# A change to a kernel

A Trainium2 kernel in Tile for eight cores. Each change is traced through the code before it is run; then its result is given, and at the end why.

## The inputs

From the reference program:

~~~python
D_MODEL = 1024
BATCH = 1
SEQ = 512
DEPTH = 2
GRID_W = 64
CTX_LEN = 256
N_MIXERS = 2
N_CONV_LAYERS = (DEPTH + 1) // 2
N_NA_LAYERS = DEPTH // 2
CONV_WIDTH = 31
NA_HEADS = 16
NA_HEAD_DIM = D_MODEL // NA_HEADS
NA_KH = 8
NA_KW = 16
NA_KB_W = 2 * NA_KW
NA_NCB = GRID_W // NA_KW
D_FF = ((8 * D_MODEL // 3 + 127) // 128) * 128
FFN_CONV_WIDTH = 3
N_MOD = 6
RMS_EPS = 1e-6
LN_EPS = 1e-5
NEG_INF = -1e30
kernel_name = 'hybrid_conv_natten_dit_block'
_drawn_inputs = setup_float32
def setup_float32(seed: int = 0) -> dict:
    key = jax.random.key(0)
    ks = iter(jax.random.split(key, 32))
    D, F = D_MODEL, D_FF
    def nrm(shape, s):
        return jax.random.normal(next(ks), shape, jnp.float32) * s
    def gain(shape):
        return 1.0 + nrm(shape, 0.05)
    return {
        'x': nrm((BATCH, SEQ, D), 1.0),
        'c': nrm((BATCH, D), 1.0),
        'ctx': nrm((BATCH, CTX_LEN, D), 1.0),
        'c_ctx': nrm((D,), 1.0),
        'mod_w': nrm((DEPTH, D, N_MOD * D), 0.5 * D ** -0.5),
        'mod_b': nrm((DEPTH, N_MOD * D), 0.02),
        'mix_pre_g': gain((DEPTH, D)),
        'mix_post_g': gain((DEPTH, D)),
        'ffn_pre_g': gain((DEPTH, D)),
        'ffn_post_g': gain((DEPTH, D)),
        'cv_w_pw1': nrm((N_CONV_LAYERS, D, 2 * D), D ** -0.5),
        'cv_b_pw1': nrm((N_CONV_LAYERS, 2 * D), 0.02),
        'cv_w_dw': nrm((N_CONV_LAYERS, CONV_WIDTH, D), CONV_WIDTH ** -0.5),
        'cv_b_dw': nrm((N_CONV_LAYERS, D), 0.02),
        'cv_ln_g': gain((N_CONV_LAYERS, D)),
        'cv_ln_b': nrm((N_CONV_LAYERS, D), 0.02),
        'cv_w_pw2': nrm((N_CONV_LAYERS, D, D), D ** -0.5),
        'cv_b_pw2': nrm((N_CONV_LAYERS, D), 0.02),
        'na_w_qkv': nrm((N_NA_LAYERS, D, 3 * D), D ** -0.5),
        'na_w_o': nrm((N_NA_LAYERS, D, D), D ** -0.5),
        'na_rpb': nrm((N_NA_LAYERS, NA_HEADS, 2 * NA_KH - 1, 2 * NA_KW - 1), 0.5),
        'ffn_w_up': nrm((DEPTH, D, 2 * F), D ** -0.5),
        'ffn_w_dw': nrm((DEPTH, FFN_CONV_WIDTH, F), FFN_CONV_WIDTH ** -0.5),
        'ffn_b_dw': nrm((DEPTH, F), 0.02),
        'ffn_w_down': nrm((DEPTH, F, D), F ** -0.5),
    }
def setup_float32(seed=0):
    import zlib
    import numpy as np
    out = dict(_drawn_inputs(seed))
    spreads = {}
    factors = {'mix_pre_g': 2.71,
     'mix_post_g': 2.726,
     'ffn_post_g': 2.815,
     'cv_b_pw1': 8.0,
     'cv_b_dw': 3.941,
     'cv_ln_g': 2.868,
     'cv_ln_b': 7.479,
     'cv_b_pw2': 4.441,
     'ffn_b_dw': 7.896}
    for name, (base, spread) in spreads.items():
        noise = np.random.default_rng([zlib.crc32(name.encode()), seed]).standard_normal(out[name].shape)
        drawn = base * np.exp(spread * noise) if base else spread * noise
        out[name] = jnp.asarray(drawn.astype(out[name].dtype))
    for name, factor in factors.items():
        out[name] = (out[name] * factor).astype(out[name].dtype)
    return out
def setup_inputs():
    return {k: jnp.asarray(v).astype(jnp.bfloat16) for k, v in setup_float32(0).items()}
~~~

## The kernel

This version passes the check below. Lines that stand in the diff are not repeated here, as marked.

~~~python
import numpy as np
import ml_dtypes
from concourse import mybir
from concourse.masks import make_identity
import concourse.bass as bass
BF = mybir.dt.bfloat16
F32 = mybir.dt.float32
A = mybir.AluOpType
AF = mybir.ActivationFunctionType
AX = mybir.AxisListType
G8 = [list(range(8))]
ALL = ("core_a", "core_b", "hbm")
KT = 8
def input_shard_spec():
    return {
        "x": (None, ALL, None),
        "ctx": (None, ALL, None),
        "cv_w_dw": (None, None, ALL),
        "cv_b_dw": (None, ALL),
        "ffn_w_dw": (None, None, ALL),
        "ffn_b_dw": (None, ALL),
        "ffn_w_down": (None, ALL, None),
        "na_rpb": (None, ALL, None, None),
    }
class St:
    def __init__(self, name, n, cond):
        self.name, self.n, self.N, self.c = name, n, 8 * n, cond
def kernel(tc, ins, outs):
    nc = tc.nc
    out = outs[0]
    ins = {k: v[:] for k, v in ins.items()}
    V, S, PE, GP, SP = nc.vector, nc.scalar, nc.tensor, nc.gpsimd, nc.sync
    lat, ctx = St("l", 64, 0), St("c", 32, 1)
    streams = (lat, ctx)
    anti_np = np.ascontiguousarray(np.eye(128, dtype=ml_dtypes.bfloat16)[::-1])
    mask = np.zeros((128, 3, 8, 32), np.float32)
    for v, (q0, ks) in enumerate([(0, 0), (16, 8), (48, 32)]):
        for p in range(128):
            qc = q0 + 15 - (p % 16)
            c0 = min(max(qc - 8, 0), 48)
            for j in range(32):
                if not (c0 <= ks + j < c0 + 16):
                    mask[p, v, :, j] = -1e30
    consts_np = np.concatenate([anti_np, mask.reshape(128, 768).astype(ml_dtypes.bfloat16)], axis=1)
    consts_d = nc.inline_tensor(consts_np, name="consts_tab")
    with (
        tc.sbuf_pool(name="sb", bufs=1) as sb,
        tc.psum_pool(name="mm", bufs=5) as pmm,
# ... lines 49 to 54 stand in the diff
        def W(name, shape, dt=BF, tag=None, bufs=1):
            return wk.tile(shape, dt, name=name, tag=tag or name, bufs=bufs)
        def mm_ps(dt=F32):
            return pmm.tile([128, 512], dt, name="mmps", tag="mm")
        def sm_ps(dt=F32):
            return psm.tile([128, 512 if dt == F32 else 1024], dt, name="smps", tag="sm")
        pid = SP.partition_id()
        identt = T("identt", [128, 128])
        make_identity(nc, identt[:])
        ident = identt[:]
        mod_w = ins["mod_w"]
        w1d = ins["cv_w_pw1"][0]
        def kp(ap):
# ... lines 68 to 76 stand in the diff
        xt = T("xt", [96, 1024])
        SP.dma_start(xt[0:64], ins["x"][0])
# ... lines 79 to 101 stand in the diff
            return r.unsqueeze(1).to_broadcast([128, 8, n])
        def mean_sq(st, sq):
            ps = sm_ps()
            for k in range(KT):
                PE.matmul(ps[:, 0:st.n], lhsT=ones[:], rhs=sq[:, k], start=(k == 0), stop=(k == KT - 1))
# ... lines 107 to 120 stand in the diff
            shared[name] = t
            return t
        m0a = D("m0a", [128, 8, 2 * 2], F32)
        m0b = D("m0b", [128, 8, 4 * 2], F32)
        m1 = D("m1", [128, 8, 6 * 2], F32)
        for st in streams:
            st.xg = D("xg" + st.name, [128, 8, 8 * st.n])
            st.vg = D("vg" + st.name, [128, 8, st.n])
            st.ag = [[D(f"ag{l}{st.name}{h}", [128, 8, 4 * st.n]) for h in range(2)] for l in range(2)]
            st.nch = 4 if st is lat else 2
            st.rs = [[D(f"rs0{st.name}{i}", [128, 8, 8 // st.nch * st.n]) for i in range(st.nch)]]
        lat.ag.append([D(f"ag2l{h}", [128, 8, 256]) for h in range(2)])
        lat.rs.append([D(f"rs1l{i}", [128, 8, 128]) for i in range(4)])
        og = D("og", [128, 8, 64])
        fin = D("fin", [128, 8, 512])
        with tc.collective(replica_groups=G8, shared_outs=[t[:] for t in shared.values()], sems=len(shared)) as cc:
            sems = dict(zip(shared, cc.sems))
            def allgather(name, src):
                d = shared[name]
                inc = cc.remote_dma_broadcast_einops(d[:], src, remote_sem=sems[name], repeat="R p f -> S p R f")
                cc.wait_inc(sems[name], inc, acquire=[d[:]])
            def alltoall(name, src):
                d = shared[name]
                inc = cc.remote_dma_broadcast_einops(d[:], src, remote_sem=sems[name], rearrange="R p S f -> S p R f")
# ... lines 145 to 159 stand in the diff
            xv = xT_ps[:, 0:768].rearrange("p (k t) -> p k t", k=8)
            lat.x = T("xl", [128, 8, 64], F32)
            ctx.x = T("xc", [128, 8, 32], F32)
            V.tensor_copy(lat.x[:], xv[:, :, 0:64])
            V.tensor_copy(ctx.x[:], xv[:, :, 64:96])
            v2T_ps = sm_ps(BF)
            PE.transpose(v2T_ps[:, 0:44], v2[:], ident[0:44, 0:44])
            v2T = T("v2T", [128, 44], F32)
            V.tensor_copy(v2T[:], v2T_ps[:, 0:44])
            def mods(w, ntile, mb, dst):
                ps = sm_ps()
                for j in range(ntile):
                    for k in range(KT):
                        PE.matmul(ps[:, 2 * j:2 * j + 2], lhsT=w[:, k, j * 128:(j + 1) * 128], rhs=cs[:, k],
                                  start=(k == 0), stop=(k == KT - 1))
                mo = T("mo" + dst, [128, ntile, 2], F32)
                V.tensor_tensor(mo[:], ps[:, 0:2 * ntile].rearrange("p (j c) -> p j c", c=2),
                                mb.unsqueeze(2).to_broadcast([128, ntile, 2]), op=A.add)
# ... lines 178 to 188 stand in the diff
            for t in range(31):
                V.tensor_scalar(dg[:, t], ident, v2T[:, 12 + t:13 + t], None, op0=A.mult)
            def mcol(m, i, c):
                return m[:].rearrange("p r (j c) -> p (r j) c", c=2)[:, 8 * i:8 * i + 8, c]
            sh1 = T("sh1", [128, 8, 2])
            V.tensor_copy(sh1[:], m0a[:].rearrange("p r (j c) -> p (r j) c", c=2)[:, 0:8])
            b1 = T("b1", [128, 2, 2], F32)
            ps = sm_ps()
            for h in range(2):
                for k in range(KT):
                    PE.matmul(ps[:, 2 * h:2 * h + 2], lhsT=w1[:, k, h * 128:(h + 1) * 128], rhs=sh1[:, k],
                              start=(k == 0), stop=(k == KT - 1))
            V.tensor_tensor(b1[:], ps[:, 0:4].rearrange("p (h c) -> p h c", c=2),
                            v2T[:, 2:4].unsqueeze(2).to_broadcast([128, 2, 2]), op=A.add)
            for st in streams:
                st.g1 = T("g1" + st.name, [128, 8], F32)
                V.scalar_tensor_tensor(st.g1[:], mcol(m0a, 1, st.c), 1.0, v2T[:, 4:12], op0=A.add, op1=A.mult)
                st.w1 = T("w1" + st.name, [128, 8, 256])
                for k in range(KT):
                    V.tensor_scalar(st.w1[:, k], w1[:, k], st.g1[:, k:k + 1], None, op0=A.mult)
            for st in streams:
                N, n = st.N, st.n
                pa, pg = mm_ps(), mm_ps()
                for h, p in ((1, pg), (0, pa)):
                    for k in range(KT):
                        st.first = PE.matmul(p[:, 0:N], lhsT=st.w1[:, k, h * 128:(h + 1) * 128],
                                  rhs=st.xg[:].rearrange("p r (k t) -> p r k t", k=8)[:, :, k],
                                  start=(k == 0), stop=(k == KT - 1))
                sg = W("sg" + st.name, [128, N], BF)
                S.activation(sg[:], pg[:, 0:N], AF.Sigmoid, bias=b1[:, 1, st.c:st.c + 1], scale=1.0)
                st.u = T("u" + st.name, [128, N + 30])
# ... lines 220 to 245 stand in the diff
                for t in range(31):
                    PE.matmul(pc[:, 0:N], lhsT=dg[:, t], rhs=st.u[:, t:t + N], start=(t == 0), stop=(t == 30))
                st.v = T("v" + st.name, [128, 8, n])
# ... lines 249 to 283 stand in the diff
            rp = T("rp", [30, 64])
            V.memset(rp[:], 0.0)
            SP.dma_start(rp[:, 16:47], ins["na_rpb"][0].rearrange("h a b -> (h a) b"))
            rscr = drp.tile([2, 15, 64], BF, name="rscr")
            SP.dma_start(rscr[:].rearrange("h a b -> (h a) b"), rp[:])
            wide = T("wide", [128, 2, 8, 48])
            base = rscr[:]
            for h in range(2):
                for r in range(8):
# ... lines 293 to 303 stand in the diff
                    V.scalar_tensor_tensor(t[:], mcol(m, i, st.c), 1.0, vec(gi, l), op0=A.add, op1=A.mult)
# ... lines 305 to 325 stand in the diff
                    st.sent = V.tensor_tensor(a[:, kk], t[:, kk], sh[:, kk].unsqueeze(2).to_broadcast([128, 4, n]), op=A.add)
                    allgather(name + str(h), a[:, kk].rearrange("p k t -> p (k t)"))
            def kview(agt):
                vs = [a[:].rearrange("p r (k t) -> p r k t", k=4) for a in agt]
                return [vs[k // 4][:, :, k % 4] for k in range(KT)]
            def ffn(st, l, agt, rst):
# ... lines 332 to 361 stand in the diff
                    for mi in range(cpm):
                        m = c * cpm + mi
                        pd = mm_ps()
                        for j, (h, w) in enumerate(hs):
                            PE.matmul(pd[:, 0:N], lhsT=wdn[l][0:w, j, m * 128:(m + 1) * 128], rhs=h[0:w], start=(j == 0), stop=(j == 2))
                        pdv = pd[:, 0:N].rearrange("p (r t) -> p r t", r=8)
                        if mi % 2:
                            V.tensor_copy(snd[:, :, mi], pdv)
                        else:
                            S.activation(snd[:, :, mi], pdv, AF.Copy)
                    alltoall(rst[c], snd[:].rearrange("p r m t -> p r (m t)"))
# ... lines 373 to 383 stand in the diff
                st.gpost2 = coef(0, 3, "gpo2", st, m0b, 3, False)
                st.sh2 = mcol(m0b, 1, st.c)
# ... lines 386 to 392 stand in the diff
                ms_ps = mean_sq(st, sq)
                m2 = W("m2" + st.name, [128, n], F32)
                V.tensor_tensor(m2[:], mu[:], mu[:], op=A.mult)
                V.tensor_tensor(m2[:], ms_ps, m2[:], op=A.subtract)
# ... lines 397 to 432 stand in the diff
            sh2 = mcol(m1, 3, 0)
            al = kview(lat.ag[1])
            ac_ = kview(ctx.ag[1])
            att = T("att", [128, 4096], tag="xgl")
            qz = att[:, 0:1024].rearrange("p (h f) -> p h f", h=2)
            V.memset(qz[64:128, 0], 0.0)
            V.memset(qz[0:64, 1], 0.0)
            kT_ = att[:, 1024:1536]
            kc = att[:, 1536:1792]
            vl = att[:, 2048:3072].rearrange("p (a b) -> p a b", a=8)
            vc = att[:, 1792:2048].rearrange("p (a b) -> p a b", a=2)
            def proj(o, src, N):
                p = mm_ps()
                for k in range(KT):
                    PE.matmul(p[:, 0:N], lhsT=wqkv[:, k, o * 128:(o + 1) * 128], rhs=src[k], start=(k == 0), stop=(k == KT - 1))
                return p
            def blk(ap):
                return ap.rearrange("p (r b c) -> p b r c", b=4, c=16)
            p = proj(0, al, 512)
            V.tensor_scalar(qz[0:64, 0].rearrange("p (b r c) -> p b r c", b=4, r=8), blk(p[0:64]), 0.125, None, op0=A.mult)
# ... lines 453 to 459 stand in the diff
            for n4 in range(4):
                src = pv[:, :, kst[n4]:kst[n4] + 32]
                if n4 % 2:
# ... lines 463 to 522 stand in the diff
            V.tensor_copy(xb[:], lat.x[:])
            xo_ps = sm_ps(BF)
            for k in range(KT):
                hp = slice(64 * (k // 4), 64 * (k // 4) + 64)
                PE.transpose(xo_ps[hp, (k % 4) * 128:(k % 4 + 1) * 128], xb[:, k], ident)
            xo = T("xo", [128, 512])
            V.tensor_copy(xo[:], xo_ps[:, 0:512])
            allgather("fin", xo[:])
            ov = out[0].rearrange("(r t) (h d) -> h t r d", r=8, h=2)
            for h in range(2):
                SP.dma_start(ov[h], fin[64 * h:64 * h + 64])
~~~

## The check

Each version is built for the chip and then run in the instruction-level simulator with its race detector on. The run must end, and the outputs must be finite and agree with the reference within bounds. A version can fail by a data race, a semaphore race, a deadlock, NaN or inf, wrong values, a read of memory that it has not written, or a refusal by the build. The simulator fills memory that was never written with NaN and refuses most reads of bytes that still belong to an earlier tile. Tile gives a tile its slot at its first write; tiles of one tag take their slots in the order in which the code first writes them, while other ready work may be reordered; a deadlock over slots is found when the kernel is built. The race detector takes semaphore waits and drains, with what follows from them, as order. Queue order serves between TensorE's matmuls and transposes, except in the row-tile case below; on another engine it does not order a compute instruction's write after an earlier compute instruction's read, whatever the distance. It also counts as data races, when nothing orders them, two engines on one PSUM bank and 32-partition quadrant, reads included; two matmuls from different row tiles of one tiling mode into one bank and quadrant; and two Pool instructions in which different Q7 cores both read or both write the same 16 partitions, the cores being counted from each operand's start partition. A wait on an engine's compute instruction covers its earlier compute instructions. Most reads of SBUF or PSUM bytes last written under another tensor's name are refused, padding included.

## Change 1, to the kernel above

~~~diff
--- before.py
+++ after.py
@@ -49,6 +49,7 @@
         tc.psum_pool(name="sm", bufs=3) as psm,
         tc.tile_pool(name="dr", bufs=1, space=bass.MemoryType.DRAM) as drp,
         tc.sbuf_pool(name="wk", bufs=1) as wk,
+        tc.manual_schedule(engines={mybir.EngineType.SP}),
     ):
         def T(name, shape, dt=BF, tag=None):
             return sb.tile(shape, dt, name=name, tag=tag or name)
@@ -68,9 +69,18 @@
             return ap.rearrange("(k p) c -> p k c", p=128)
         def krow(ap):
             return ap.rearrange("(k p) -> k p", p=128)
+        SYNC = mybir.DependencyInfo(mybir.DependencyClass.Sync, mybir.DependencyReason.DATA)
+        chain = []
         def gate(d, on):
-            tc.add_manual_dep(d.ins, on.ins.name, mybir.DependencyInfo(mybir.DependencyClass.Sync, mybir.DependencyReason.DATA),
-                              reason="load order")
+            tc.add_manual_dep(d.ins, on.ins.name, SYNC, reason="load order")
+        def load(dst, src, on=None):
+            d = SP.dma_start(dst, src)
+            if on is not None:
+                gate(d, on)
+            if len(chain) >= 3:
+                gate(d, chain[-3])
+            chain.append(d)
+            return d
         crow = T("crow", [16, 128])
         SP.dma_start(crow[0:8], krow(ins["c"][0]))
         S.dma_start(crow[8:16], krow(ins["c_ctx"]))
@@ -79,23 +89,26 @@
         S.dma_start(xt[64:96], ins["ctx"][0])
         mw0a = T("mw0a", [128, 8, 256])
         SP.dma_start(mw0a[:], kp(mod_w[0, :, bass.ds(pid * 256, 256)]))
+        v2 = T("v2", [44, 128])
+        SP.dma_start(v2[0:2], krow(ins["mod_b"][0, bass.ds(pid * 256, 256)]))
+        SP.dma_start(v2[2:4], ins["cv_b_pw1"][0].rearrange("(h q) -> h q", h=2)[:, bass.ds(pid * 128, 128)])
         w1 = T("w1", [128, 8, 256])
         SP.dma_start(w1[:, :, 128:256], kp(w1d[:, bass.ds(pid * 128 + 1024, 128)]))
         SP.dma_start(w1[:, :, 0:128], kp(w1d[:, bass.ds(pid * 128, 128)]))
-        v2 = T("v2", [44, 128])
-        SP.dma_start(v2[0:2], krow(ins["mod_b"][0, bass.ds(pid * 256, 256)]))
-        for h in range(2):
-            SP.dma_start(v2[2 + h:3 + h], ins["cv_b_pw1"][:, bass.ds(pid * 128 + 1024 * h, 128)])
         S.dma_start(v2[4:12], krow(ins["mix_pre_g"][0]))
         S.dma_start(v2[12:43], ins["cv_w_dw"][0])
         S.dma_start(v2[43:44], ins["cv_b_dw"])
         ones = T("ones", [128, 128])
         V.memset(ones[:], 1.0 / 1024)
-        one1 = T("one1", [1, 64])
-        V.memset(one1[:], 1.0)
         eps_r, eps_l = T("eps_r", [128, 1], F32), T("eps_l", [128, 1], F32)
         V.memset(eps_r[:], 1e-6)
         V.memset(eps_l[:], 1e-5)
+        dmy = T("dmy", [128, 8], F32)
+        sel = T("sel", [8, 8, 64])
+        V.tensor_copy(sel[:], ident[0:8, 0:8].unsqueeze(2).to_broadcast([8, 8, 64]))
+        def table(func, after, slot):
+            S.activation(dmy[:, slot:slot + 1], after, func, bias=eps_l[:, 0:1], scale=0.0)
+        table(AF.Silu, eps_r[:, 0:1], 0)
         def bc_t(g, n):
             return g.unsqueeze(2).to_broadcast([128, 8, n])
         def bc_k(r, n):
@@ -107,14 +120,10 @@
             return ps[:, 0:st.n]
         def rstd_of(st, ps, eps):
             l = W("lnv" + st.name, [128, st.n], F32)
-            S.activation(l[:], ps, AF.Ln, bias=eps[:, 0:1], scale=1.0)
+            S.activation(l[:], ps, AF.Sqrt, bias=eps[:, 0:1], scale=1.0)
             r = W("rst" + st.name, [128, st.n], F32)
-            S.activation(r[:], l[:], AF.Exp, scale=-0.5)
+            V.reciprocal(r[:], l[:])
             return r
-        def square(st, src):
-            sq = W("sq" + st.name, [128, 8, st.n], BF)
-            S.activation(sq[:], src, AF.Square)
-            return sq
         shared = {}
         def D(name, shape, dt=BF):
             t = T(name, shape, dt)
@@ -145,15 +154,9 @@
                 cc.wait_inc(sems[name], inc, acquire=[d[:]])
             cT_ps = sm_ps(BF)
             PE.transpose(cT_ps[:, 0:16], crow[:], ident[0:16, 0:16])
-            cT = T("cT", [128, 16], F32)
-            V.tensor_copy(cT[:], cT_ps[:, 0:16])
-            ce = T("ce", [128, 16], F32)
-            S.activation(ce[:], cT[:], AF.Exp, scale=-1.0)
-            V.tensor_scalar(ce[:], ce[:], 1.0, None, op0=A.add)
-            V.reciprocal(ce[:], ce[:])
             cs = T("cs", [128, 8, 2])
-            V.tensor_tensor(cs[:].rearrange("p k c -> p c k"), cT[:].rearrange("p (c k) -> p c k", c=2),
-                            ce[:].rearrange("p (c k) -> p c k", c=2), op=A.mult)
+            S.activation(cs[:].rearrange("p k c -> p c k"), cT_ps[:, 0:16].rearrange("p (c k) -> p c k", c=2), AF.Silu)
+            table(AF.Sqrt, cs[:, 0, 0:1], 1)
             xT_ps = sm_ps(BF)
             for k in range(KT):
                 PE.transpose(xT_ps[:, k * 96:(k + 1) * 96], xt[:, k * 128:(k + 1) * 128], ident[0:96, 0:96])
@@ -178,11 +181,33 @@
                 allgather(dst, mo[:].rearrange("p j c -> p (j c)"))
             mods(mw0a, 2, v2T[:, 0:2], "m0a")
             for st in streams:
-                sq = square(st, st.x[:])
+                sq = W("sq" + st.name, [128, 8, st.n], BF)
+                S.activation(sq[:], st.x[:], AF.Square)
                 r = rstd_of(st, mean_sq(st, sq), eps_r)
-                st.xn = T("xn" + st.name, [128, 8, st.n])
-                V.tensor_tensor(st.xn[:], st.x[:], bc_k(r[:], st.n), op=A.mult)
+                st.xn = T("xn" + st.name, [128, 8, st.n], tag="xn" + st.name)
+                st.sent = V.tensor_tensor(st.xn[:], st.x[:], bc_k(r[:], st.n), op=A.mult)
                 allgather("xg" + st.name, st.xn[:].rearrange("p k t -> p (k t)"))
+            table(AF.Sigmoid, r[:, 0:1], 2)
+            late = ctx.sent
+            mw0b = T("mw0b", [128, 8, 512], tag="mw")
+            for h in range(4):
+                load(mw0b[:, 2 * h:2 * h + 2], kp(mod_w[0, 256 * h:256 * h + 256, bass.ds(pid * 512 + 2048, 512)]), late)
+            v1 = T("v1", [90, 128])
+            for i, nm in enumerate(["mix_pre_g", "mix_post_g", "ffn_pre_g", "ffn_post_g"]):
+                SP.dma_start(v1[16 * i:16 * i + 16], ins[nm].rearrange("l (k p) -> (l k) p", p=128))
+            for i, nm in enumerate(["cv_ln_g", "cv_ln_b"]):
+                SP.dma_start(v1[64 + 8 * i:72 + 8 * i], krow(ins[nm][0]))
+            SP.dma_start(v1[80:84], krow(ins["mod_b"][0, bass.ds(pid * 512 + 2048, 512)]))
+            SP.dma_start(v1[84:90], krow(ins["mod_b"][1, bass.ds(pid * 768, 768)]))
+            bpw2 = T("bpw2", [8, 128])
+            SP.dma_start(bpw2[:], krow(ins["cv_b_pw2"][0]))
+            wp2 = T("wp2", [128, 8, 1024], tag="wbig")
+            for h in range(8):
+                load(wp2[:, h], ins["cv_w_pw2"][0, 128 * h:128 * h + 128])
+            v3 = T("v3", [8, 352])
+            for l in range(2):
+                SP.dma_start(v3[4 * l:4 * l + 3], ins["ffn_w_dw"][l])
+                SP.dma_start(v3[4 * l + 3:4 * l + 4], ins["ffn_b_dw"][l:l + 1])
             def vec(i, l):
                 return v1T[:, 16 * i + 8 * l:16 * i + 8 * l + 8]
             dg = T("dg", [128, 31, 128])
@@ -220,26 +245,7 @@
                 V.memset(st.u[:, 0:15], 0.0)
                 V.memset(st.u[:, N + 15:N + 30], 0.0)
                 V.scalar_tensor_tensor(st.u[:, 15:15 + N], pa[:, 0:N], b1[:, 0, st.c:st.c + 1], sg[:], op0=A.add, op1=A.mult)
-            late = lat.first
-            mw0b = T("mw0b", [128, 8, 512], tag="mw")
-            for h in range(2):
-                gate(SP.dma_start(mw0b[:, 4 * h:4 * h + 4], kp(mod_w[0, 512 * h:512 * h + 512, bass.ds(pid * 512 + 2048, 512)])), late)
-            v1 = T("v1", [98, 128])
-            for i, nm in enumerate(["mix_pre_g", "mix_post_g", "ffn_pre_g", "ffn_post_g"]):
-                gate(S.dma_start(v1[16 * i:16 * i + 16], ins[nm].rearrange("l (k p) -> (l k) p", p=128)), late)
-            for i, nm in enumerate(["cv_ln_g", "cv_ln_b", "cv_b_pw2"]):
-                S.dma_start(v1[64 + 8 * i:72 + 8 * i], krow(ins[nm][0]))
-            SP.dma_start(v1[88:92], krow(ins["mod_b"][0, bass.ds(pid * 512 + 2048, 512)]))
-            SP.dma_start(v1[92:98], krow(ins["mod_b"][1, bass.ds(pid * 768, 768)]))
-            v3 = T("v3", [8, 352])
-            for l in range(2):
-                S.dma_start(v3[4 * l:4 * l + 3], ins["ffn_w_dw"][l])
-                S.dma_start(v3[4 * l + 3:4 * l + 4], ins["ffn_b_dw"][l:l + 1])
-            bpw2 = T("bpw2", [1, 1024])
-            S.dma_start(bpw2[:], ins["cv_b_pw2"])
-            wp2 = T("wp2", [128, 8, 1024], tag="wbig")
-            for h in range(8):
-                SP.dma_start(wp2[:, h], ins["cv_w_pw2"][0, 128 * h:128 * h + 128])
+            table(AF.Sqrt, sg[:, 0:1], 3)
             for st in streams:
                 N, n = st.N, st.n
                 pc = mm_ps()
@@ -249,35 +255,36 @@
                 st.ev = S.activation(st.v[:].rearrange("p r t -> p (r t)"), pc[:, 0:N], AF.Identity, bias=v2T[:, 43:44], scale=1.0)
                 alltoall("vg" + st.name, st.v[:])
             v1T_ps = sm_ps(BF)
-            PE.transpose(v1T_ps[:, 0:98], v1[:], ident[0:98, 0:98])
-            v1T = T("v1T", [128, 98], F32)
-            V.tensor_copy(v1T[:], v1T_ps[:, 0:98])
+            PE.transpose(v1T_ps[:, 0:90], v1[:], ident[0:90, 0:90])
+            v1T = T("v1T", [128, 90], F32)
+            V.tensor_copy(v1T[:], v1T_ps[:, 0:90])
             v3T = T("v3T", [128, 3, 8], F32)
             v3T_ps = sm_ps(BF)
             for j in range(3):
                 w = 128 if j < 2 else 96
                 PE.transpose(v3T_ps[0:w, 8 * j:8 * j + 8], v3[:, j * 128:j * 128 + w], ident[0:8, 0:8])
                 V.tensor_copy(v3T[0:w, j], v3T_ps[0:w, 8 * j:8 * j + 8])
-            ln_g, ln_b = v1T[:, 64:72], v1T[:, 72:80]
-            mods(mw0b, 4, v1T[:, 88:92], "m0b")
+            lnb = T("lnb", [128, 16])
+            V.tensor_copy(lnb[:], v1T_ps[:, 64:80])
+            ln_g, ln_b = lnb[:, 0:8], lnb[:, 8:16]
+            mods(mw0b, 4, v1T[:, 80:84], "m0b")
             wup, wdn = [], []
             def load_ffn(l, on):
                 u = T(f"wup{l}", [128, 8, 704], tag="wup")
                 for q in range(2):
                     for h in range(2):
-                        d = SP.dma_start(u[:, 4 * q:4 * q + 4, 352 * h:352 * h + 352],
-                                         kp(ins["ffn_w_up"][l, 512 * q:512 * q + 512, bass.ds(pid * 352 + 2816 * h, 352)]))
-                        gate(d, on)
+                        load(u[:, 4 * q:4 * q + 4, 352 * h:352 * h + 352],
+                                         kp(ins["ffn_w_up"][l, 512 * q:512 * q + 512, bass.ds(pid * 352 + 2816 * h, 352)]), on)
                 dn = T(f"wdn{l}", [128, 3, 1024], tag="wdn")
                 for j in range(3):
                     w = 128 if j < 2 else 96
-                    SP.dma_start(dn[0:w, j], ins["ffn_w_down"][l, 128 * j:128 * j + w])
+                    load(dn[0:w, j], ins["ffn_w_down"][l, 128 * j:128 * j + w])
                 wup.append(u)
                 wdn.append(dn)
-            load_ffn(0, lat.ev)
+            load_ffn(0, None)
             mw1 = T("mw1", [128, 8, 768], tag="mw")
             for h in range(4):
-                SP.dma_start(mw1[:, 2 * h:2 * h + 2], kp(mod_w[1, 256 * h:256 * h + 256, bass.ds(pid * 768, 768)]))
+                load(mw1[:, 2 * h:2 * h + 2], kp(mod_w[1, 256 * h:256 * h + 256, bass.ds(pid * 768, 768)]))
             cst = T("cst", [128, 896])
             SP.dma_start(cst[:], consts_d[:])
             anti = cst[:, 0:128]
@@ -293,11 +300,6 @@
                     src = bass.AP(tensor=base.tensor, offset=base.offset + h * 960 + r * 64,
                                   ap=[[1, 16], [64, 8], [1, 48]])
                     SP.dma_start(wide[16 * r:16 * r + 16, h], src)
-            btm = T("btm", [128, 2, 3, 256])
-            for v, off in enumerate([16, 8, 0]):
-                for h in range(2):
-                    GP.tensor_tensor(btm[:, h, v].rearrange("p (k j) -> p k j", k=8), wide[:, h, :, off:off + 32],
-                                     cst[:, 128 + 256 * v:384 + 256 * v].rearrange("p (k j) -> p k j", k=8), op=A.add)
             def coef(l, i, name, st, m, gi, plus1):
                 t = T(name + str(l) + st.name, [128, 8], F32)
                 if plus1:
@@ -305,21 +307,36 @@
                 else:
                     V.tensor_tensor(t[:], mcol(m, i, st.c), vec(gi, l), op=A.mult)
                 return t
-            def post_add(st, y, gpost):
+            def post_add(st, chunks, gpost):
                 n = st.n
-                sq = square(st, y)
+                sq = W("sq" + st.name, [128, 8, n], BF)
                 t = W("pt" + st.name, [128, 8, n], F32, tag="pt" + st.name)
-                V.tensor_tensor(t[:], y, bc_t(gpost, n), op=A.mult)
-                r = rstd_of(st, mean_sq(st, sq), eps_r)
-                V.tensor_tensor(t[:], t[:], bc_k(r[:], n), op=A.mult)
-                V.tensor_tensor(st.x[:], st.x[:], t[:], op=A.add)
-            def pre_send(st, gpre, sh, name):
+                ps = sm_ps()
+                for k0, k1, y in chunks:
+                    S.activation(sq[:, k0:k1], y, AF.Square)
+                    V.tensor_tensor(t[:, k0:k1], y, gpost[:, k0:k1].unsqueeze(2).to_broadcast([128, k1 - k0, n]), op=A.mult)
+                    for k in range(k0, k1):
+                        PE.matmul(ps[:, 0:n], lhsT=ones[:], rhs=sq[:, k], start=(k == 0), stop=(k == KT - 1))
+                r = rstd_of(st, ps[:, 0:n], eps_r)
+                for h in range(2):
+                    kk = slice(4 * h, 4 * h + 4)
+                    V.tensor_tensor(t[:, kk], t[:, kk], r[:].unsqueeze(1).to_broadcast([128, 4, n]), op=A.mult)
+                    V.tensor_tensor(st.x[:, kk], st.x[:, kk], t[:, kk], op=A.add)
+            def pre_send(st, gpre, sh, name, nxt=None):
                 n = st.n
-                sq = square(st, st.x[:])
-                t = W("pt" + st.name, [128, 8, n], F32, tag="pt" + st.name)
-                V.tensor_tensor(t[:], st.x[:], bc_t(gpre, n), op=A.mult)
-                r = rstd_of(st, mean_sq(st, sq), eps_r)
-                a = T("a" + name, [128, 8, n])
+                sq = W("sq" + st.name, [128, 8, n], BF)
+                t = W("xg" + st.name, [128, 8, n], BF)
+                ps = sm_ps()
+                for h in range(2):
+                    kk = slice(4 * h, 4 * h + 4)
+                    S.activation(sq[:, kk], st.x[:, kk], AF.Square)
+                    GP.tensor_tensor(t[:, kk], st.x[:, kk], gpre[:, kk].unsqueeze(2).to_broadcast([128, 4, n]), op=A.mult)
+                    for k in range(4 * h, 4 * h + 4):
+                        PE.matmul(ps[:, 0:n], lhsT=ones[:], rhs=sq[:, k], start=(k == 0), stop=(k == KT - 1))
+                r = rstd_of(st, ps[:, 0:n], eps_r)
+                if nxt is not None:
+                    table(nxt, r[:, 0:1], 4)
+                a = T("a" + name, [128, 8, n], tag="xn" + st.name)
                 for h in range(2):
                     kk = slice(4 * h, 4 * h + 4)
                     V.tensor_tensor(t[:, kk], t[:, kk], r[:].unsqueeze(1).to_broadcast([128, 4, n]), op=A.mult)
@@ -332,30 +349,41 @@
                 N, n = st.N, st.n
                 av = kview(agt)
                 hs = []
-                for j in range(3):
+                gpt, pvt = {}, {}
+                c0 = 4 * l
+                def gate_up(j):
                     w = 128 if j < 2 else 96
                     pg = mm_ps()
                     for k in range(KT):
                         PE.matmul(pg[0:w, 0:N], lhsT=wup[l][:, k, j * 128:j * 128 + w], rhs=av[k],
                                   start=(k == 0), stop=(k == KT - 1))
-                    gp = W("gp" + st.name, [128, N + 2], BF, tag="gp", bufs=2)
+                    gp = W("gp" + st.name, [128, N + 2], BF, tag="gp", bufs=3)
                     V.memset(gp[:, 0:1], 0.0)
                     V.memset(gp[:, N + 1:N + 2], 0.0)
                     S.activation(gp[0:w, 1:N + 1], pg[0:w, 0:N], AF.Copy)
+                    ac = W("ac" + st.name, [128, N], F32, tag="ac", bufs=2)
+                    V.tensor_scalar(ac[0:w], gp[0:w, 0:N], v3T[0:w, j, c0:c0 + 1], v3T[0:w, j, c0 + 3:c0 + 4], op0=A.mult, op1=A.add)
+                    for t in (1, 2):
+                        V.scalar_tensor_tensor(ac[0:w], gp[0:w, t:t + N], v3T[0:w, j, c0 + t:c0 + t + 1], ac[0:w], op0=A.mult, op1=A.add)
+                    ge = W("ge" + st.name, [128, N], BF, tag="ge", bufs=3)
+                    S.activation(ge[0:w], ac[0:w], AF.Gelu_apprx_tanh)
+                    gpt[j] = ge
+                def val_up(j):
+                    w = 128 if j < 2 else 96
                     pv = mm_ps()
                     for k in range(KT):
                         PE.matmul(pv[0:w, 0:N], lhsT=wup[l][:, k, 352 + j * 128:352 + j * 128 + w], rhs=av[k],
                                   start=(k == 0), stop=(k == KT - 1))
-                    ac = W("ac" + st.name, [128, N], F32, tag="ac", bufs=2)
-                    c0 = 4 * l
-                    V.tensor_scalar(ac[0:w], gp[0:w, 0:N], v3T[0:w, j, c0:c0 + 1], v3T[0:w, j, c0 + 3:c0 + 4], op0=A.mult, op1=A.add)
-                    for t in (1, 2):
-                        V.scalar_tensor_tensor(ac[0:w], gp[0:w, t:t + N], v3T[0:w, j, c0 + t:c0 + t + 1], ac[0:w], op0=A.mult, op1=A.add)
-                    ge = W("ge" + st.name, [128, N], BF, tag="ge", bufs=2)
-                    S.activation(ge[0:w], ac[0:w], AF.Gelu_apprx_tanh)
                     h = W(f"h{j}" + st.name, [128, N], BF)
-                    V.tensor_tensor(h[0:w], ge[0:w], pv[0:w, 0:N], op=A.mult)
+                    V.tensor_tensor(h[0:w], gpt[j][0:w], pv[0:w, 0:N], op=A.mult)
                     hs.append((h, w))
+                gate_up(0)
+                gate_up(1)
+                val_up(0)
+                gate_up(2)
+                val_up(1)
+                val_up(2)
+                table(AF.Sqrt, gpt[2][:, 0:1], 5)
                 cpm = 8 // st.nch
                 for c in range(st.nch):
                     snd = W("snd" + st.name, [128, 8, cpm, n], BF, tag="snd", bufs=2)
@@ -373,11 +401,13 @@
                 pf = sm_ps()
                 f = pf[:, 0:8 * n]
                 cw = cpm * n
+                chunks = []
                 for c in range(st.nch):
                     d = shared[rst[c]]
                     for R in range(8):
                         PE.matmul(f[:, c * cw:(c + 1) * cw], lhsT=ident, rhs=d[:, R], start=(R == 0), stop=(R == 7))
-                return f.rearrange("p (k t) -> p k t", k=8)
+                    chunks.append((c * cpm, (c + 1) * cpm, f[:, c * cw:(c + 1) * cw].rearrange("p (k t) -> p k t", t=n)))
+                return chunks
             for st in streams:
                 st.gpost1 = coef(0, 0, "gpo1", st, m0b, 1, False)
                 st.gpre2 = coef(0, 2, "gpr2", st, m0b, 2, True)
@@ -386,7 +416,8 @@
             for st in streams:
                 n = st.n
                 vg = st.vg
-                sq = square(st, vg[:])
+                sq = W("sq" + st.name, [128, 8, n], BF)
+                S.activation(sq[:], vg[:], AF.Square)
                 mu_ps = mean_sq(st, vg[:])
                 mu = W("mu" + st.name, [128, n], F32)
                 V.tensor_copy(mu[:], mu_ps)
@@ -397,36 +428,42 @@
                 z = W("z" + st.name, [128, 8, n], F32, tag="pt" + st.name)
                 V.tensor_tensor(z[:], vg[:], bc_k(mu[:], n), op=A.subtract)
                 r = rstd_of(st, m2[:], eps_l)
-                V.tensor_tensor(z[:], z[:], bc_k(r[:], n), op=A.mult)
-                V.tensor_tensor(z[:], z[:], bc_t(ln_g, n), op=A.mult)
-                V.tensor_tensor(z[:], z[:], bc_t(ln_b, n), op=A.add)
-                e = W("e" + st.name, [128, 8, n], F32)
-                S.activation(e[:], z[:], AF.Exp, scale=-1.0)
-                V.tensor_scalar(e[:], e[:], 1.0, None, op0=A.add)
-                V.reciprocal(e[:], e[:])
-                h = W("hh" + st.name, [128, 8, n], BF)
-                V.tensor_tensor(h[:], z[:], e[:], op=A.mult)
+                table(AF.Silu, r[:, 0:1], 6)
+                zb = W("zb" + st.name, [128, 8, n], BF, tag="xg" + st.name)
+                hh = W("hh" + st.name, [128, 8, n], BF)
+                for h in range(2):
+                    kk = slice(4 * h, 4 * h + 4)
+                    V.tensor_tensor(zb[:, kk], z[:, kk], r[:].unsqueeze(1).to_broadcast([128, 4, n]), op=A.mult)
+                    V.tensor_tensor(zb[:, kk], zb[:, kk], ln_g[:, kk].unsqueeze(2).to_broadcast([128, 4, n]), op=A.mult)
+                    V.tensor_tensor(zb[:, kk], zb[:, kk], ln_b[:, kk].unsqueeze(2).to_broadcast([128, 4, n]), op=A.add)
+                    S.activation(hh[:, kk], zb[:, kk], AF.Silu)
+                table(AF.Sqrt, hh[:, 4, 0:1], 7)
                 py = sm_ps()
+                PE.matmul(py[:, 0:8 * n].rearrange("p (k t) -> p k t", t=n), lhsT=bpw2[:], rhs=sel[:, :, 0:n], start=True, stop=False)
                 y = py[:, 0:8 * n].rearrange("p (k t) -> p k t", k=8)
                 for m in range(8):
                     for k in range(KT):
-                        PE.matmul(y[:, m], lhsT=wp2[:, k, m * 128:(m + 1) * 128], rhs=h[:, k], start=(k == 0), stop=False)
-                    PE.matmul(y[:, m], lhsT=bpw2[0:1, m * 128:(m + 1) * 128], rhs=one1[0:1, 0:n], start=False, stop=True)
-                post_add(st, y, st.gpost1[:])
-                pre_send(st, st.gpre2[:], st.sh2, "ag0" + st.name)
-            mods(mw1, 6, v1T[:, 92:98], "m1")
+                        PE.matmul(y[:, m], lhsT=wp2[:, k, m * 128:(m + 1) * 128], rhs=hh[:, k], start=False, stop=(m == 7 and k == KT - 1))
+                post_add(st, [(0, 4, y[:, 0:4]), (4, 8, y[:, 4:8])], st.gpost1[:])
+                pre_send(st, st.gpre2[:], st.sh2, "ag0" + st.name, AF.Gelu_apprx_tanh if st is lat else None)
+            mods(mw1, 6, v1T[:, 84:90], "m1")
             wqkv = T("wqkv", [128, 8, 384], tag="dg")
             for h in range(3):
-                gate(SP.dma_start(wqkv[:, :, h * 128:(h + 1) * 128], kp(ins["na_w_qkv"][0, :, bass.ds(pid * 128 + 1024 * h, 128)])), lat.sent)
+                load(wqkv[:, :, h * 128:(h + 1) * 128], kp(ins["na_w_qkv"][0, :, bass.ds(pid * 128 + 1024 * h, 128)]), lat.sent)
             wo = T("wo", [128, 8, 1024], tag="wbig")
             for h in range(8):
-                SP.dma_start(wo[:, h], ins["na_w_o"][0, 128 * h:128 * h + 128])
+                load(wo[:, h], ins["na_w_o"][0, 128 * h:128 * h + 128])
             for st in streams:
                 f = ffn(st, 0, st.ag[0], [f"rs0{st.name}{i}" for i in range(st.nch)])
                 post_add(st, f, st.gpost2[:])
                 gp = coef(1, 1, "gpr1", st, m1, 0, True)
-                pre_send(st, gp[:], mcol(m1, 0, st.c), "ag1" + st.name)
-            load_ffn(1, lat.sent)
+                pre_send(st, gp[:], mcol(m1, 0, st.c), "ag1" + st.name, AF.Exp if st is ctx else None)
+            load_ffn(1, None)
+            btm = T("btm", [128, 2, 3, 256])
+            for v, off in enumerate([16, 8, 0]):
+                for h in range(2):
+                    V.tensor_tensor(btm[:, h, v].rearrange("p (k j) -> p k j", k=8), wide[:, h, :, off:off + 32],
+                                     cst[:, 128 + 256 * v:384 + 256 * v].rearrange("p (k j) -> p k j", k=8), op=A.add)
             gpost1 = coef(1, 2, "gpo1b", lat, m1, 1, False)
             gpre2 = coef(1, 4, "gpr2b", lat, m1, 2, True)
             gpost2 = coef(1, 5, "gpo2b", lat, m1, 3, False)
@@ -453,7 +490,49 @@
             S.activation(qz[64:128, 1].rearrange("p (b r c) -> p b r c", b=4, r=8), blk(p[64:128]), AF.Copy, scale=0.125)
             p = proj(1, al, 512)
             S.activation(kT_[:], p[:], AF.Copy)
+            p = proj(1, ac_, 256)
+            V.tensor_copy(kc[:], p[:, 0:256])
             kst = [0, 8, 24, 32]
+            oT = T("oT", [128, 8, 64])
+            kv = kT_[:].rearrange("p (r c) -> p r c", c=64)
+            U = {}
+            def score(u):
+                n4, h = u // 2, u % 2
+                lq = qz[:, h, n4 * 128:(n4 + 1) * 128]
+                ps_ = mm_ps()
+                PE.matmul(ps_[:, 0:256], lhsT=lq, rhs=kv[:, :, kst[n4]:kst[n4] + 32], start=True, stop=False)
+                PE.matmul(ps_[:, 0:256], lhsT=anti, rhs=btm[:, h, (0, 1, 1, 2)[n4]], start=False, stop=True)
+                PE.matmul(ps_[:, 256:512], lhsT=lq, rhs=kc[:], start=True, stop=True)
+                nm = W("nm", [128, 1], F32, bufs=3)
+                V.tensor_reduce(nm[:], ps_[:], axis=AX.X, op=A.max, negate=True)
+                pr = W("pr", [128, 512], BF, bufs=3)
+                sm_ = W("sume", [128, 1], F32, bufs=3)
+                S.activation(pr[:], ps_[:], AF.Exp, bias=nm[:, 0:1], scale=1.0, accum_out=sm_[:])
+                rs_ = W("rsum", [128, 1], F32, bufs=3)
+                V.reciprocal(rs_[:], sm_[:])
+                dgr = W("dgr", [128, 128], BF, bufs=4)
+                V.tensor_scalar(dgr[:], ident, rs_[:, 0:1], None, op0=A.mult)
+                U[u] = [pr, dgr]
+            def trans(u):
+                pr, dgr = U[u]
+                pt = mm_ps()
+                for b in range(4):
+                    PE.matmul(pt[:, b * 128:(b + 1) * 128], lhsT=pr[:, b * 128:(b + 1) * 128], rhs=dgr[:], start=True, stop=True)
+                pT = W("pT", [128, 4, 128], BF, bufs=3)
+                S.activation(pT[:, 0:2].rearrange("p a b -> p (a b)"), pt[:, 0:256], AF.Copy)
+                V.tensor_copy(pT[:, 2:4].rearrange("p a b -> p (a b)"), pt[:, 256:512])
+                U[u] = pT
+            def pv_out(u):
+                n4, h = u // 2, u % 2
+                pT = U[u]
+                po = sm_ps()
+                for b in range(4):
+                    lv = vl[:, 2 * n4 + b] if b < 2 else vc[:, b - 2]
+                    PE.matmul(po[:, 0:128], lhsT=lv, rhs=pT[:, b], start=(b == 0), stop=(b == 3))
+                hp = slice(64 * h, 64 * h + 64)
+                V.tensor_copy(oT[hp, :, n4 * 16:n4 * 16 + 16], po[hp, 0:128].rearrange("p (r c) -> p r c", r=8))
+            score(0)
+            score(1)
             vT = att[:, 3072:4096].rearrange("p (b r c) -> p b r c", b=4, r=8)
             p = proj(2, al, 512)
             pv = p[:].rearrange("p (r c) -> p r c", c=64)
@@ -463,60 +542,35 @@
                     V.tensor_copy(vT[:, n4], src)
                 else:
                     S.activation(vT[:, n4], src, AF.Copy)
+            p = proj(2, ac_, 256)
+            vcT = T("vcT", [128, 256])
+            S.activation(vcT[:], p[:, 0:256], AF.Copy)
             pt8 = sm_ps(BF)
             vTf = vT[:].rearrange("p b r c -> p (b r c)")
             for g in range(8):
                 PE.transpose(pt8[:, g * 128:(g + 1) * 128], vTf[:, g * 128:(g + 1) * 128], ident)
             V.tensor_copy(vl[:].rearrange("p a b -> p (a b)"), pt8[:])
-            p = proj(1, ac_, 256)
-            S.activation(kc[:], p[:, 0:256], AF.Copy)
-            p = proj(2, ac_, 256)
-            vcT = T("vcT", [128, 256])
-            V.tensor_copy(vcT[:], p[:, 0:256])
             pt2 = sm_ps(BF)
             for g in range(2):
                 PE.transpose(pt2[:, g * 128:(g + 1) * 128], vcT[:, g * 128:(g + 1) * 128], ident)
             V.tensor_copy(vc[:].rearrange("p a b -> p (a b)"), pt2[:, 0:256])
-            oT = T("oT", [128, 8, 64])
-            kv = kT_[:].rearrange("p (r c) -> p r c", c=64)
-            for n4 in range(4):
-                for h in range(2):
-                    lq = qz[:, h, n4 * 128:(n4 + 1) * 128]
-                    ps_ = mm_ps()
-                    PE.matmul(ps_[:, 0:256], lhsT=lq, rhs=kv[:, :, kst[n4]:kst[n4] + 32], start=True, stop=False)
-                    PE.matmul(ps_[:, 0:256], lhsT=anti, rhs=btm[:, h, (0, 1, 1, 2)[n4]], start=False, stop=True)
-                    PE.matmul(ps_[:, 256:512], lhsT=lq, rhs=kc[:], start=True, stop=True)
-                    nm = W("nm", [128, 1], F32, bufs=2)
-                    V.tensor_reduce(nm[:], ps_[:], axis=AX.X, op=A.max, negate=True)
-                    pr = W("pr", [128, 512], BF, bufs=2)
-                    sm_ = W("sume", [128, 1], F32, bufs=2)
-                    S.activation(pr[:], ps_[:], AF.Exp, bias=nm[:, 0:1], scale=1.0, accum_out=sm_[:])
-                    rs_ = W("rsum", [128, 1], F32, bufs=2)
-                    V.reciprocal(rs_[:], sm_[:])
-                    dgr = W("dgr", [128, 128], BF, bufs=2)
-                    V.tensor_scalar(dgr[:], ident, rs_[:, 0:1], None, op0=A.mult)
-                    pt = mm_ps()
-                    for b in range(4):
-                        PE.matmul(pt[:, b * 128:(b + 1) * 128], lhsT=pr[:, b * 128:(b + 1) * 128], rhs=dgr[:], start=True, stop=True)
-                    pT = W("pT", [128, 4, 128], BF, bufs=2)
-                    if h:
-                        V.tensor_copy(pT[:].rearrange("p a b -> p (a b)"), pt[:])
-                    else:
-                        S.activation(pT[:].rearrange("p a b -> p (a b)"), pt[:], AF.Copy)
-                    po = sm_ps()
-                    for b in range(4):
-                        lv = vl[:, 2 * n4 + b] if b < 2 else vc[:, b - 2]
-                        PE.matmul(po[:, 0:128], lhsT=lv, rhs=pT[:, b], start=(b == 0), stop=(b == 3))
-                    hp = slice(64 * h, 64 * h + 64)
-                    V.tensor_copy(oT[hp, :, n4 * 16:n4 * 16 + 16], po[hp, 0:128].rearrange("p (r c) -> p r c", r=8))
+            for i in range(2, 11):
+                if i < 8:
+                    score(i)
+                if i == 8:
+                    table(AF.Sqrt, U[7][0][:, 0:1], 0)
+                if 0 <= i - 2 < 8:
+                    trans(i - 2)
+                if 0 <= i - 3 < 8:
+                    pv_out(i - 3)
             alltoall("og", oT[:])
             py = sm_ps()
             y = py[:].rearrange("p (k t) -> p k t", k=8)
             for m in range(8):
                 for k in range(KT):
                     PE.matmul(y[:, m], lhsT=wo[:, k, m * 128:(m + 1) * 128], rhs=og[:, k], start=(k == 0), stop=(k == KT - 1))
-            post_add(lat, y, gpost1[:])
-            pre_send(lat, gpre2[:], sh2, "ag2l")
+            post_add(lat, [(0, 4, y[:, 0:4]), (4, 8, y[:, 4:8])], gpost1[:])
+            pre_send(lat, gpre2[:], sh2, "ag2l", AF.Gelu_apprx_tanh)
             f = ffn(lat, 1, lat.ag[2], [f"rs1l{i}" for i in range(4)])
             post_add(lat, f, gpost2[:])
             xb = T("xb", [128, 8, 64])
~~~

### Trace

1. The diff, hunk by hunk.
   - Context: `tc.manual_schedule(engines={...SP})` fixes SP order.
   - `load`/`chain`: each load is gated on the third load before it.
   - `v2` loads move earlier. `one1` goes. `dmy` [128,8] F32, `sel` [8,8,64] and `table(func, after, slot)` are new.
   - `rstd_of`: Sqrt plus `V.reciprocal`. `square` is inlined.
   - `cs` comes from one Silu out of PSUM.
   - `xn` shares a tag with later `a` tiles. `mw0b`, `v1` (90 rows), `bpw2` [8,128], `wp2` and `v3` loads move before the conv.
   - `lnb`; `load_ffn` uses `load`; `btm` moves to VectorE, later.
   - `post_add` works over chunks; `pre_send` uses GpSimd and two halves.
   - `ffn`: `gate_up`/`val_up` are interleaved, with `gp` and `ge` at bufs=3 and `table(AF.Sqrt, gpt[2][:, 0:1], 5)`.
   - Conv tail: `zb`, Silu, bias matmul with `sel`.
   - Attention: `score`/`trans`/`pv_out` pipeline. Final calls pass chunk lists.

2. SP order: can a fixed queue wait on something behind itself? `mw0b` loads wait on `late = ctx.sent`, a VectorE multiply that needs `xt`, all loaded earlier. `mw1` (tag "mw", one slot) waits for the matmuls of `mods(mw0b, 4, v1T[:, 80:84], "m0b")`, which need `v1` and `cs`, both earlier on SP. `wo` waits for the last read of `wp2`, and `wqkv` for `dg` and the `ag0` `lat.sent`; both producers depend only on loads issued before. `load_ffn(1, None)` waits for both layer-0 `ffn` calls, whose weights came earlier. `gate(d, chain[-3])` always points backwards. No cycle shows in the printed lines.

3. `v1` rows: 4 x 16 = 64, then 64:72, 72:80, 80:84 (512/128 = 4) and 84:90 (768/128 = 6). All 90 rows are written before `PE.transpose(v1T_ps[:, 0:90], ...)`. Readers use 80:84 and 84:90, and `lnb` copies 64:80. `v2[2:4]` takes two rows of 128 from `cv_b_pw1`, as the loop did. The indices agree.

4. Bias matmul: is the sum still right? `lhsT=bpw2[:]` is [8,128] and `sel[k',k,t]` is the identity entry (k',k), so the output at (p,k,t) is `bpw2[k,p]`. It has `start=True` over 8n columns, at most 512 fp32, exactly one bank. The following 64 matmuls use `start=False`. The Trainium skill's PSUM page says such a matmul adds where the written bit is set, and the first one set it over every column used. The K=8 and K=128 matmuls are not two row tiles of one tiling mode, and their queue order serves. Closed.

5. `post_add` in chunks: while ScalarE squares and VectorE scales chunk 0 of `f`, can PE write chunk 1 in the same bank? All of `ffn`'s identity matmuls are traced before `post_add`, and same-bank pairs of different engines within one tensor are serialised by the scheduler. Chunks for lat are (0,2),(2,4),(4,6),(6,8), so `k` runs 0..7 with start at 0 and stop at 7. For ctx they are (0,4),(4,8). Each square is written before its matmul. Likewise the two half evacuations of `pt` by ScalarE and VectorE are ordered by the tracker.

6. `pre_send`: `GP.tensor_tensor(t[:, kk], st.x..., gpre...)` has SBUF operands only, legal for GpSimd. Both halves split by the same partitions per core and touch disjoint columns, so no two cores meet in one 16-partition block. VectorE's later in-place multiply reads GpSimd's output through a tracked dependency.

7. Attention slots: `pr` has bufs=3. Scores 0,1 precede the loop; at i=2 come `score(2)`, `trans(0)`; at i=3 `score(3)` takes the slot `trans(0)` freed, then `trans(1)`, `pv_out(0)`; at i=10 only `pv_out(7)` remains. `dgr` with 4 and `pT` with 3 are ample. `kc` is now written before `score(0)`, and `vl`, `vc` before the first `pv_out`. `mm` holds two or three live tiles of 5. `table(AF.Sqrt, U[7][0][:, 0:1], 0)` runs at i=8, before `trans(7)` replaces `U[7]`; `pr` is written on all 128 partitions.

8. `ffn` slots: order is gate 0, gate 1, val 0, gate 2, val 1, val 2. `ge` takes slots 0,1,2 and `ac` alternates over 2. Each `ac` is released after its Gelu, `hs` is appended in order 0,1,2, and no slot wait points forward.

9. The inputs of each `table`: the activation reads `after` even with `scale=0.0`, so are all named partitions written? `eps_r[:, 0:1]`: memset on 128. `cs[:, 0, 0:1]`: 128. `r[:, 0:1]`: reciprocal on 128. `sg[:, 0:1]`: 128. `hh[:, 4, 0:1]`: 128, written by the second half. The bias `eps_l` is memset before. That leaves `gpt[2][:, 0:1]`.

10. `gpt[2]` is the `ge` of `gate_up(2)`. There `w = 128 if j < 2 else 96`, so w = 96, and its only writer is `S.activation(ge[0:w], ac[0:w], AF.Gelu_apprx_tanh)`, partitions 0 to 95. Does anything fill 96 to 127? `ge` has no memset (the memsets on `gp` belong to another tile), and `val_up` reads only `gpt[j][0:w]`. `table` reads `gpt[2][:, 0:1]`, all 128 partitions. In the first call, `ffn(lat, 0, ...)`, `ge` tiles j=0,1,2 take three slots of a tag first used here. The third slot's partitions 96 to 127 at column 0 have therefore never been written under this tile. In later calls, whatever slot j=2 receives, those rows could at best hold an earlier tile's bytes, also refused.

11. Could the read be harmless because `dmy` is never used? The check names the read itself as a failure. Under the simulator's fill those rows hold NaN, and 0 x NaN would leave NaN in `dmy` column 5. `scale=0.0` does not remove the read, and no schedule avoids it, because the writer covers 96 rows in every order.

12. Weighing: SP order, the chunked accumulation, the bias group and the attention pipeline close by the quoted lines. The one certain fault is the 128-partition read of a 96-partition `ge` in the first layer-0 lat feed-forward. It should be met as a read of unwritten memory; NaN appearing in `dmy` is the alternative face of the same access. The forecast is a refusal of that read.

Verdict before the run: it reads memory that it has not written, or goes out of bounds (chance of passing: 5 in 100).

### Result

The version read memory that it had not written, or went out of bounds.

~~~text
concourse.bass_interp.WorkerFailure: Worker process crashed during simulation: 1 (exit code 1), 2 (exit code 1), 3 (exit code 1), 4 (exit code 1), 5 (exit code 1), 6 (exit code 1), 7 (exit code 1), 8 (exit code 1)
Worker 1 raised RuntimeError: Attempt to read data for sbuf tensor gel_1038 (id: 139) accessed memory that's partially uninitialized
(The other workers' errors are in this exception's `raised`, and on stderr.)
~~~

## Trying a fix

Step 10 found this fault. The message's `gel_1038` is the lat `ge` tile bound to `gpt[2]`: 96 partitions written, 128 read by `table(AF.Sqrt, gpt[2][:, 0:1], 5)`. The helper must take a row count, so that the call still waits for the last Gelu.

~~~diff
--- before.py
+++ after.py
@@ -107,6 +107,6 @@
         sel = T("sel", [8, 8, 64])
         V.tensor_copy(sel[:], ident[0:8, 0:8].unsqueeze(2).to_broadcast([8, 8, 64]))
-        def table(func, after, slot):
-            S.activation(dmy[:, slot:slot + 1], after, func, bias=eps_l[:, 0:1], scale=0.0)
+        def table(func, after, slot, rows=128):
+            S.activation(dmy[0:rows, slot:slot + 1], after, func, bias=eps_l[0:rows, 0:1], scale=0.0)
         table(AF.Silu, eps_r[:, 0:1], 0)
         def bc_t(g, n):
@@ -384,5 +384,5 @@
                 val_up(1)
                 val_up(2)
-                table(AF.Sqrt, gpt[2][:, 0:1], 5)
+                table(AF.Sqrt, gpt[2][0:96, 0:1], 5, 96)
                 cpm = 8 // st.nch
                 for c in range(st.nch):
~~~

Input, bias and output of that activation now all cover partitions 0 to 95, which the Gelu of `gate_up(2)` writes; the other calls keep 128 fully written rows. No tile, slot or space is added, and the dependency on `gpt[2]` stays. The stop came in or near the first feed-forward, so the attention pipeline and the second layer may not have run and could hide another fault. The printed lines there show none. Chance of passing: 80 in 100.

The patched version passed the check.

The run confirms that the 96-row read closes the refusal and that the checker finds no second fault; the patched version was not run on a chip. The patch cures the fault: the read of unwritten rows is gone, and nothing of the change is given up. Passing `gpt[1][:, 0:1]` would also read written rows, but would no longer wait for the Gelu of `gate_up(2)`.

## Why change 1 failed

The deciding rule is the check's: most reads may cover only bytes that have been written under that tile's name. Before the change the one printed reader of `ge`, the multiply into `h[0:w]`, took `ge[0:w]`, so the short last block never mattered.

On a chip only `dmy` column 5 would be computed from stale values. No printed line reads `dmy` again and none writes an output from it, so only the checker objects (not run).

The trace in hindsight. Steps 9 and 10 decided it, and they hold. Step 7 is right at "before `trans(7)` replaces `U[7]`": `trans(7)` comes at i = 9, after the table at i = 8.

Step 12 left open whether the fault might show as NaN in `dmy`; the result settles that the read itself is refused. The pass of the patched version settles, for the simulator, the doubts about SP order, the `sel` bias group, the chunked `post_add` and the attention slots. Step 2 rested partly on code that is left out, as it said with "in the printed lines". One of its details is wrong: the matmuls of `mods(mw0b, ...)`, which `mw1` waits for, read `mw0b` and `cs`, and only the add after them reads `v1T`. Its conclusion does not change, since `mw0b` and `v1` are both loaded before `mw1` on SP.

To carry over. When a dummy activation is added to preload a table and takes its input from a working tile, compare the partitions it reads with those that tile's writers cover in the short last block; a scale of 0 does not remove the read of a bf16 tile such as `ge`.
